# A change to a kernel

A Trainium2 kernel in raw Bass. Each change is traced through the code before it is run; then its result is given, and at the end why.

## The inputs

From the reference program:

~~~python
D_MODEL = 1024
BATCH = 1
SEQ = 256
DEPTH = 1
PLE_DIM = 256
GDN_HEADS = 4
GDN_DK = 128
GDN_DV = 128
CONV_WIDTH = 4
MLSTM_HEADS = 4
MLSTM_DQK = 64
MLSTM_DV = 128
CHUNK = 64
D_FF = -(-(8 * D_MODEL) // (3 * 256)) * 256
GDN_QK = GDN_HEADS * GDN_DK
GDN_V = GDN_HEADS * GDN_DV
ML_QK = MLSTM_HEADS * MLSTM_DQK
ML_V = MLSTM_HEADS * MLSTM_DV
IN_SIZES = (GDN_QK, GDN_QK, GDN_V, GDN_V, GDN_HEADS, GDN_HEADS,
            ML_QK, ML_QK, ML_V, ML_V, MLSTM_HEADS, MLSTM_HEADS,
            D_MODEL, D_MODEL)
IN_WIDTH = 2 * GDN_QK + 2 * GDN_V + 2 * GDN_HEADS + 2 * ML_QK + 2 * ML_V + 2 * MLSTM_HEADS + 2 * D_MODEL
CONV_CH = 2 * GDN_QK + GDN_V
NORM_EPS = 1e-6
DEPTH_2 = 2
N_MIXERS = 2
D_RNN = 128 * round(4 * D_MODEL / (3 * 128))
LRU_BLOCKS = 16
LRU_BLOCK = D_RNN // LRU_BLOCKS
LRU_C = 8.0
FOX_HEADS = 16
FOX_HEAD_DIM = D_MODEL // FOX_HEADS
QUERY_BLOCK = 128
PEER_HEADS = 8
PEER_KEYS = 128
PEER_EXPERTS = PEER_KEYS * PEER_KEYS
PEER_TOPK = 16
def setup_inputs(seed=0):
    out = dict(first_inputs(seed))
    for name, value in second_inputs(seed + 1).items():
        if name != "x":
            out[name + "_2"] = value
    return out
def setup_inputs(seed=0):
    import zlib
    import numpy as np
    out = dict(_drawn_inputs(seed))
    spreads = {}
    factors = {'gdn_norm': 2.963,
     'ml_i_bias': 64.0,
     'ml_norm': 3.13,
     'g_ple': 5.319,
     'l0_mix_norm_g_2': 3.135,
     'l0_lru_conv_b_2': 2.8,
     'l0_lru_ra_b_2': 8.0,
     'l0_lru_ri_b_2': 8.0,
     'l0_ffn_norm_g_2': 3.676,
     'l0_ffn_mod_b_2': 4.596,
     'l1_mix_norm_g_2': 8.0,
     'l1_mix_mod_b_2': 7.51,
     'l1_fox_q_norm_g_2': 8.0,
     'l1_fox_k_norm_g_2': 8.0,
     'l1_ffn_norm_g_2': 4.329,
     'l1_ffn_mod_b_2': 5.663}
    for name, (base, spread) in spreads.items():
        noise = np.random.default_rng([zlib.crc32(name.encode()), seed]).standard_normal(out[name].shape)
        drawn = base * np.exp(spread * noise) if base else spread * noise
        out[name] = __import__('jax').numpy.asarray(drawn.astype(out[name].dtype))
    for name, factor in factors.items():
        out[name] = (out[name] * factor).astype(out[name].dtype)
    return out
~~~

## The kernel

This version passes the check below. Parts that the changes do not touch are left out, as marked.

~~~python
from contextlib import ExitStack
import numpy as np
import concourse.bass as bass
from concourse import mybir
F32 = mybir.dt.float32
F32R = mybir.dt.float32r
U32 = mybir.dt.uint32
ACT = mybir.ActivationFunctionType
ALU = mybir.AluOpType
AX = mybir.AxisListType
P = 128
T = 256
TT = T // P
D = 1024
KD = D // P
EPS = 1e-6
# ... lines 17 to 19 left out
CUT = 3
SLOT = 1024
BANKS = 4
QKV_FIRST = 6
PLACED = 4
# ... lines 25 to 29 left out
GH = 4
FF = 2816
FFG = FF // P
BLK = 88
NBLK = 16
RT = NBLK * BLK // P
FH = 16
FE = 64
# ... lines 38 to 42 left out
MODS = 4
LATE_MODS = 2 * 24
STREAM = [
# ... lines 46 to 53 stand in the diff
    ("fox_out", 8, 1024, P, True),
    ("peer1_q", 16, 1024, P, True), ("peer1_keys", 2, 1024, P, False), ("peer1_experts", 2 * KEYS, 1024, P, True),
# ... lines 56 to 59 left out
    first, last = P * j // BLK * BLK, (P * j + P - 1) // BLK * BLK + BLK - 1
# ... lines 61 to 66 left out
for _name, _count, _w, _p, _cut in STREAM:
    TILE0[_name] = _n
    _n += _count
    if _cut:
        CUT0[_name] = _q
        _q += _count
_end = _q - 1
# ... lines 74 to 80 stand in the diff
CONSTS = [("ident", P), ("upper", P), ("ones", P), ("heads", P), ("iota", P), ("mask", 2 * P),
# ... lines 82 to 84 left out
for _name, _w in CONSTS:
# ... lines 86 to 95 left out
for _name, _w in VECS:
# ... lines 97 to 106 left out
class Steps:
    def __init__(self, eng, sem, own):
        self.eng, self.sem, self.own, self.count, self.last = eng, sem, own, {}, None
    def did(self, ins, name=None):
        if isinstance(name, tuple):
            self.last = name
        else:
            name = name or self.own
            self.count[name] = self.count.get(name, 0) + 1
            self.last = (name, self.count[name])
        ins.then_inc(self.sem(self.last[0]), 1)
    def settle(self):
        self.eng.wait_ge(self.sem(self.last[0]), self.last[1])
# ... lines 120 to 148 left out
def count_outs():
    at, n, stages = {}, 0, []
    def stage(name, count):
        nonlocal n
# ... lines 153 to 159 stand in the diff
    stage("mqk", 4)
    stage("mv", 4)
    stage("gz", 4)
    stage("mo", 4)
    stage("gates", 16)
# ... lines 165 to 186 stand in the diff
                    if name != "v":
# ... lines 188 to 190 left out
                elif kind not in ("values", "part"):
                    stage(f"fox_{kind}{i}", 1)
# ... lines 193 to 199 stand in the diff
for _name in OUT_STAGES:
    _kind = _name if _name in TWO_BANKS else _name.rstrip("0123456789")
    if _kind == "fox_sums":
        BANK_OF.append(2 + int(_name[8:]) % 2)
    elif _kind in OWN_BANK:
# ... lines 205 to 209 left out
def last_on(bank, n):
    return max(k for k in range(n + 1) if BANK_OF[k] == bank)
# ... lines 212 to 219 left out
for _name, _count in (("mv", 2), ("ffn_down", 2 * KD), ("lru_out", KD), ("peer0_experts", KEYS),
                      ("fox_v", 4), ("peer1_experts", KEYS)):
# ... lines 222 to 241 left out
def tile_used(name, i):
# ... lines 243 to 248 stand in the diff
        return "mod_tiles_added", 24 + i + 1
# ... lines 250 to 255 left out
        return ("outs", OUT0[f"fox_v{j // 2}"] + 2) if j % 2 else ("tiles_used", USED0["fox_v"] + j // 2 + 1)
# ... lines 257 to 263 left out
    if name == "lru_in":
        return "outs", lru_out_of("xg"[i % 2], i // 2) + 1
    if name == "qkv":
# ... lines 267 to 273 stand in the diff
    for name_, _, width, rows, _ in STREAM:
        if name_ == name:
            return rows, (P * DOWN[i % 3] if name == "ffn_down" else P * RECUR[i % 2] if name == "lru_out" else width)
EARLY_MODS = [("mod0", i) for i in range(24)] + [("mod1", i) for i in range(24)]
# ... lines 278 to 285 stand in the diff
assert _n == len(EARLY_MODS)
def late_mods_after(s):
    return list(range(s * LATE_MODS // KEYS, (s + 1) * LATE_MODS // KEYS))
def stage_tiles(name, count):
# ... lines 290 to 300 stand in the diff
            order += [own[KEYS + s]] + [("late_mods", i) for i in late_mods_after(s)]
# ... lines 302 to 311 left out
def build(nc, streams, xT, pT, consts, vecs, small_w, fox_f_w, lru_gate_w, out):
    with ExitStack() as ctx:
        sem = Signals(nc, ctx)
        def sb(name, shape, dt=F32):
            return ctx.enter_context(nc.sbuf_tensor(name, shape, dt))
# ... lines 317 to 325 left out
        rstd = sb("rstd", [P, T])
        mod = sb("mod", [P, 24 * MODS])
        modg = sb("modg", [P, KD * MODS])
        csilu = sb("csilu", [P, KD])
        lruc = sb("lruc", [P, 6, RT])
        tiny = sb("tiny", [P, 512])
# ... lines 332 to 334 left out
        with nc.sbuf_tensor("late_sums", [P, 4, SLOT], F32) as late_sums:
            pass
        hs = sb("hs", [P, 2, KD, T], F32R)
        wts = sb("wts", [P, 3, 2, T], F32R)
        mm = ctx.enter_context(nc.psum_tensor("mm", [P, BANKS, 512], F32))
        ms = ctx.enter_context(nc.psum_tensor("ms", [P, 4, 512], F32))
# ... lines 341 to 346 left out
        def v(name, a=None, b=None, p=P):
            lo, hi = VEC0[name]
            return vec[0:p, lo + (a or 0):(hi if b is None else lo + b)]
        ident, upper, ones, heads64, iota = cst("ident"), cst("upper"), cst("ones"), cst("heads"), cst("iota")
        free = [0]
        def area(n, at=None):
            a = free[0] if at is None else at
            free[0] = a + n
            assert free[0] <= KEYS * T
            return work[:, a:a + n]
        def parts(groups, at=None):
# ... lines 358 to 362 left out
        gz = area(GH * T).rearrange("p (j t) -> p j t", j=GH)
        mq = area(2 * T).rearrange("p (j t) -> p j t", j=2)
        mk = area(2 * T).rearrange("p (j t) -> p j t", j=2)
        mv = area(TT * 512).rearrange("p (c f) -> p c f", c=TT)
        mo = area(GH * T).rearrange("p (j t) -> p j t", j=GH)
        gates = area(16 * T).rearrange("p (j t) -> p j t", j=16)
# ... lines 369 to 393 left out
        mixs = parts(KD)
# ... lines 395 to 401 left out
        pleg = area(KD * T).rearrange("p (j t) -> p j t", j=KD)
        mod0_sums = area(3 * SLOT).rearrange("p (g n) -> p g n", g=3)
# ... lines 404 to 409 stand in the diff
        lt = area(RT * T).rearrange("p (j t) -> p j t", j=RT)
# ... lines 411 to 416 left out
        fys = parts(KD, 0)
# ... lines 418 to 453 left out
        hf = scratch[:, :].rearrange("p (j t) -> p j t", j=KD)
# ... lines 455 to 492 left out
        fnm = col(454, 6).rearrange("p (b c) -> p b c", b=3)
# ... lines 494 to 499 stand in the diff
            eng.wait_ge(sem("outs"), n + 1)
        def out_taken(eng, n):
            eng.wait_ge(sem(f"bank{BANK_OF[n]}_taken"), NTH[n])
        def taken(n):
            return f"bank{BANK_OF[n]}_taken", NTH[n]
# ... lines 505 to 511 stand in the diff
            sp_.dma_start(wfox[:, :, :], fox_f_w).then_inc(sem("wfox_loaded"), 16)
            sp_.dma_start(masks, consts[:, CON_KEPT:CONSTW]).then_inc(sem("masks_loaded"), 16)
            def load(n, which):
                w = which.shape[-1]
                sp_.dma_start(ring[:, n % RAW, 0:w], which).then_inc(sem(f"slot{n % RAW}_loaded"), 16)
            def load_one(n):
                name, i = TILES[n]
                src = streams[name]
                if n >= RAW:
                    what, value = raw_free(n - RAW)
                    sp_.wait_ge(sem(what), value)
# ... lines 523 to 531 left out
            while n < len(TILES):
# ... lines 533 to 535 left out
                if name.endswith("experts") and i == RAW - 1:
# ... lines 537 to 539 left out
                    with sp_.Fori(1, rounds) as r:
                        for j in range(RAW):
# ... lines 542 to 550 stand in the diff
            def bank(n):
                if NTH[n] > 1:
                    pe.wait_ge(sem(f"bank{BANK_OF[n]}_taken"), NTH[n] - 1)
                return mm[:, BANK_OF[n], :]
# ... lines 555 to 575 left out
            def group(dst, pairs, first=True):
                for i, (a, b) in enumerate(pairs):
# ... lines 578 to 593 stand in the diff
                        low_ready(q)
                    for k in range(KD):
                        if s_ != 1:
                            pe.wait_ge(sem("h_low" if b_ else "h_high"), KD * H_NORMS.index(i) + k + 1)
                        ins_ = pe.matmul(dst_, ws[k][a_], hs[:, b_, k, :], start=s_ == 0 and k == 0,
                                         stop=s_ == 2 and k == KD - 1, skip_group_check=True)
                return ins_
# ... lines 601 to 607 stand in the diff
                    q, wh, wl = parts_of(stage, t)
                    ws = [(wh[:, k * m:(k + 1) * m], wl[:, k * m:(k + 1) * m]) for k in range(rows)]
                    dst_ = bank(OUT0[stage] + t if out_of is None else out_of(t))[0:m, 0:T]
                    if t == 0 and after_norm is not None:
# ... lines 612 to 617 stand in the diff
                        q, wh, wl = parts_of(stage, 2 * p_ + half)
                        ws = [(wh[:, k * 256:(k + 1) * 256], wl[:, k * 256:(k + 1) * 256]) for k in range(4)]
                        for c in range(TT):
                            n_ = OUT0[stage] + 2 * p_ + c
                            acts = [(hs[:, 0, 4 * half + k, c * P:(c + 1) * P],
# ... lines 623 to 635 left out
            def sum_mods(which, dst_, name):
                pe.wait_ge(sem("mod_tiles_added"), 24 * (which + 1))
                sums_ = (mod0_sums, mod1_sums)[which]
                for i in range(24):
                    ins = pe.matmul(dst_[:, i:i + 1], sums_[:, i // KD, i % KD * P:(i % KD + 1) * P], ones[:, 0:1],
                                    start=True, stop=True, skip_group_check=True)
                S.did(ins, name)
            def sum_late_mods(groups_, dst_):
                for g in groups_:
                    pe.wait_ge(sem("late_mods_added"), KD * (g + 1))
                    for j in range(KD):
                        ins = pe.matmul(dst_[:, KD * g + j:KD * g + j + 1], late_sums[:, g % 4, j * P:(j + 1) * P],
                                        ones[:, 0:1], start=True, stop=True, skip_group_check=True)
                    ins.then_inc(sem("late_mods_summed"), 1)
            def across(dst_, column, first=True):
                return pe.matmul(dst_, column.to_broadcast([P, P]), ident, start=first, stop=True, skip_group_check=True)
# ... lines 652 to 658 stand in the diff
            dst = bank(OUT0["small"])
# ... lines 660 to 826 left out
            branch("branch_a", groups_of(oas))
# ... lines 828 to 835 stand in the diff
            for m in range(KD):
                dst = bank(OUT0["ffn_down"] + m)[:, 0:T]
                k0 = 0
                for i, rows in enumerate(DOWN):
                    q, wh, wl = parts_of("ffn_down", 3 * m + i)
                    ws = [(wh[:, k * P:(k + 1) * P], wl[:, k * P:(k + 1) * P]) for k in range(rows)]
# ... lines 842 to 858 stand in the diff
# ... lines 859 to 877 left out
            for m in range(KD):
                dst = bank(OUT0["lru_out"] + m)[:, 0:T]
                k0 = 0
                for half, rows in enumerate(RECUR):
# ... lines 882 to 885 left out
# ... lines 886 to 893 stand in the diff
# ... lines 894 to 966 left out
                if L == 0:
                    pe.wait_ge(sem("late_mods_taken"), 1)
                for b in range(4):
                    c, half = b % 2, b // 2
                    pe.wait_ge(sem(f"values{c}_out"), 2 * L + half + 1)
                    for j in range(4):
                        m = 4 * half + j
                        ins = pe.transpose(mm[:, m // 2, m % 2 * T + c * P:m % 2 * T + (c + 1) * P],
# ... lines 975 to 983 stand in the diff
                if kind_ != "v":
                    ws = [(wh[:, k * P:(k + 1) * P], wl[:, k * P:(k + 1) * P]) for k in range(KD)]
                    dst_ = bank(OUT0[f"fox_{kind_}{j}"])[:, 0:T]
# ... lines 987 to 1056 left out
                    fox_out_part(i, 0, 6)
# ... lines 1058 to 1082 stand in the diff
                    if i <= 2:
# ... lines 1084 to 1089 left out
            def ahead(stage, t, more=CUT - 1):
                end = min(CUT0[stage] + t + more, RUN_END[stage])
                while cuts_made[0] <= end:
                    q = cuts_made[0]
                    name, i = CUTS[q]
                    n_ = TILE_AT[name, i]
                    tile_ready(act, n_)
                    if q >= CUT:
                        what, value = cut_free(q - CUT)
                        act.wait_ge(sem(what), value)
                    rows, width = tile_shape(name, i)
                    act.activation(high[0:rows, q % CUT, 0:width], ring[0:rows, n_ % RAW, 0:width], ACT.Copy) \
                        .then_inc(sem("high_done"), 1)
                    cuts_made[0] += 1
            def evacuate(n, dst, func=ACT.Copy, m=P, width=T):
                out_ready(act, n)
                src = mm[0:m, BANK_OF[n], 0:width]
# ... lines 1107 to 1118 stand in the diff
                S.did(act.activation(cv[:, j, :], cv[:, j, :], ACT.Silu), "qkv_active")
# ... lines 1120 to 1198 left out
# ... lines 1199 to 1231 stand in the diff
                n = lru_out_of("ra", j)
                out_ready(act, n)
                S.did(act.activation(lr[:, j, :], mm[:, BANK_OF[n], 0:T], ACT.Sigmoid,
                                     bias=v("ra_b", j, j + 1)), taken(n))
# ... lines 1236 to 1241 left out
            act.wait_ge(sem("lru_rate"), 1)
# ... lines 1243 to 1259 left out
            for j in range(RT):
# ... lines 1261 to 1273 stand in the diff
                    ahead(f"peer{L}_q", j)
# ... lines 1275 to 1326 left out
                for half in range(2):
# ... lines 1328 to 1336 stand in the diff
                if kind in ("q", "k"):
                    n, at = OUT0[f"fox_{kind}{j}"], (2 * j + (kind == "k")) * T
# ... lines 1339 to 1406 left out
        def _(dve):
            S = Steps(dve, sem, "dve_step")
            def tt(out_, a, b, op, name=None):
                S.did(dve.tensor_tensor(out_, a, b, op), name)
            def ts(out_, a, s1, s2, op0, op1=None, name=None):
                S.did(dve.tensor_scalar(out_, a, s1, s2, op0, *([op1] if op1 is not None else [])), name)
            def stt(out_, a, s, b, op0, op1, name=None, **kw):
                S.did(dve.scalar_tensor_tensor(out=out_, in0=a, scalar=s, in1=b, op0=op0, op1=op1, **kw), name)
            def bank(n, m=P, width=T):
# ... lines 1416 to 1436 stand in the diff
                        S.settle()
                    hi_ = hs[:, 0, k, :].bitcast(F32)
                    if i <= 2:
                        tt(hs[:, 1, k, :], hf[:, k, :], hi_, ALU.subtract, "h_low")
                    else:
                        m = (i - 4) * 24 + k
                        stt(hs[:, 1, k, :], hf[:, k, :], mod[:, m:m + 1], hi_, ALU.add, ALU.subtract, "h_low")
            def cut_parts(high_, low_, src, name=None):
                S.settle()
# ... lines 1446 to 1451 stand in the diff
                src, dst = bank(n), cv[:, j, :]
# ... lines 1453 to 1626 left out
            def finish_mods(a_, b_, sums_, name):
                tt(mod[:, a_:b_], sums_, v("mod_b", a_, b_), ALU.add, name)
            def finish_gains(i):
                gains = modg[:, KD * i:KD * (i + 1)]
                S.settle()
                ts(gains, mod[:, 24 * i + 8:24 * i + 16], 1.0, None, ALU.add)
                S.settle()
                tt(gains, gains, v("norms2", KD * i, KD * (i + 1)), ALU.mult)
# ... lines 1635 to 1637 left out
            for j in range(8):
                n = OUT0["branch_b"] + j
                tt(gates[:, 8 + j, :], bank(n), gates[:, 8 + j, :], ALU.mult, taken(n))
# ... lines 1641 to 1660 stand in the diff
                    tile_ready(dve, n)
                    sums_, k = (mod0_sums if which == "mod0" else mod1_sums)[:, i // KD, :], i % KD
                    if k == 0:
                        ins = dve.tensor_scalar(sums_, ring[:, n % RAW, :], csilu[:, 0:1], None, ALU.mult)
                    else:
                        dve.wait_ge(sem("mod_tiles_added"), done)
# ... lines 1667 to 1674 stand in the diff
                tt(ffact[:, j % 2, :], src, up[:, j % 2, :], ALU.mult, taken(n))
                cut_parts(ffs_[:, 0, j, :], ffs_[:, 1, j, :], ffact[:, j % 2, :], "ffact_cut")
# ... lines 1677 to 1724 stand in the diff
                out_taken(dve, lru_out_of("ri", j))
# ... lines 1726 to 1757 left out
# ... lines 1758 to 1764 stand in the diff
# ... lines 1765 to 1808 left out
                def add_late_mod(m):
# ... lines 1810 to 1814 left out
                    if k == 0:
                        if g >= 4:
                            dve.wait_ge(sem("late_mods_summed"), g - 3)
                        ins = dve.tensor_scalar(sums_, ring[:, n % RAW, :], csilu[:, 0:1], None, ALU.mult)
                    else:
                        dve.wait_ge(sem("late_mods_added"), m)
                        ins = dve.scalar_tensor_tensor(out=sums_, in0=ring[:, n % RAW, :], scalar=csilu[:, k:k + 1],
                                                       in1=sums_, op0=ALU.mult, op1=ALU.add)
                    ins.then_inc(sem("late_mods_added"), 1)
# ... lines 1824 to 1837 left out
                for s_ in range(KEYS):
# ... lines 1839 to 1841 left out
                    if L == 0:
                        for m in late_mods_after(s_):
                            add_late_mod(m)
# ... lines 1845 to 1850 stand in the diff
                        .then_inc(sem("values0_out"), 1)
                for m in range(KD):
                    if m % 4 == 0:
# ... lines 1854 to 1865 stand in the diff
                if c or L:
# ... lines 1867 to 1910 left out
            def slot_weights(L, c):
# ... lines 1912 to 1917 left out
                tt(route[:, c, 2, :].rearrange("p (j k) -> p j k", j=PH), expo[:, c],
# ... lines 1919 to 1924 stand in the diff
                tt(ffz, src, v("fox_fb").unsqueeze(1).to_broadcast([P, TT, 16]), ALU.add, taken(n))
# ... lines 1926 to 2019 left out
    at = np.cumsum([0, 512, 512, 512, 512, 4, 4, 256, 256, 512, 512, 4, 4, 1024, 1024])
    gq, gk, gv, gz, gb, ga, mq, mk, mv, mo, mi, mf, ta, tb = (w_in[:, s:e] for s, e in zip(at[:-1], at[1:]))
# ... lines 2022 to 2031 left out
    s["mod0"], s["mod1"], s["late_mods"] = mod_tiles[0:24], mod_tiles[24:48], mod_tiles[48:96]
# ... lines 2033 to 2043 left out
    fox_in = {"q": columns(fox[:, 0:D]), "k": columns(fox[:, D:2 * D]), "v": columns(fox[:, 2 * D:3 * D], 4),
              "og": columns(fox[:, 3 * D + FH:])}
    s["fox_in"] = np.stack([fox_in[kind][j] for kind, j in FOX_TILES])
    s["fox_out"] = columns(a["l1_fox_out_w_2"])
    for L in range(2):
# ... lines 2049 to 2104 left out
~~~

## The check

Each version is built for the chip and then run in the instruction-level simulator with its race detector on. The run must end, and the outputs must be finite and agree with the reference within bounds. A version can fail by a data race, a semaphore race, a deadlock, NaN or inf, wrong values, a read of memory that it has not written, or a refusal by the build. The simulator fills memory that was never written with NaN and refuses most reads of bytes that still belong to an earlier tile. The race detector takes semaphore waits and drains, with what follows from them, as order. Queue order serves between TensorE's matmuls and transposes, except in the row-tile case below; on another engine it does not order a compute instruction's write after an earlier compute instruction's read, whatever the distance. It also counts as data races, when nothing orders them, two engines on one PSUM bank and 32-partition quadrant, reads included; two matmuls from different row tiles of one tiling mode into one bank and quadrant; and two Pool instructions in which different Q7 cores both read or both write the same 16 partitions, the cores being counted from each operand's start partition. A wait on an engine's compute instruction covers its earlier compute instructions. Most reads of SBUF or PSUM bytes last written under another tensor's name are refused, padding included.

## Change 1, to the kernel above

~~~diff
--- before.py
+++ after.py
@@ -46,8 +46,8 @@
     ("qkv", 12, 1024, P, True), ("mqk", 4, 1024, P, True), ("mv", 4, 1024, P, True), ("gz", 4, 1024, P, True),
     ("mo", 4, 1024, P, True), ("gates", 16, 1024, P, True),
     ("branch_a", 4, 1024, P, True), ("branch_b", 4, 1024, P, True), ("w_out", 8, 1024, P, True),
-    ("ffn_up", 2 * FFG, 1024, P, True), ("mod0", 24, 1024, P, False), ("ffn_down", 24, 1024, P, True), ("ple_gate", 8, 1024, P, True),
-    ("ple", 2, 1024, P, False), ("mod1", 24, 1024, P, False),
+    ("ffn_up", 2 * FFG, 1024, P, True), ("mod0", 24, 1024, P, False), ("ffn_down", 24, 1024, P, True), ("ple", 2, 1024, P, False), ("ple_gate", 8, 1024, P, True),
+    ("mod1", 24, 1024, P, False),
     ("lru_in", 2 * RT, 1024, P, True), ("lru_out", 2 * KD, 1024, P, True),
     ("peer0_q", 16, 1024, P, True), ("peer0_keys", 2, 1024, P, False), ("peer0_experts", 2 * KEYS, 1024, P, True),
     ("late_mods", LATE_MODS, 1024, P, False), ("fox_in", 32, 1024, P, True),
@@ -74,7 +74,7 @@
 for _name, _count, _w, _p, _cut in reversed(STREAM):
     if _cut:
         RUN_END[_name] = _end
-        if _name in ("ple_gate", "lru_in", "lru_out", "peer0_q"):
+        if _name in ("ple_gate", "lru_in", "lru_out"):
             _end = CUT0[_name] - 1
     elif _name in ("ple", "peer0_keys", "peer1_keys"):
         _end = min([CUT0[k] for k in CUT0 if TILE0[k] > TILE0[_name]]) - 1
@@ -153,7 +153,6 @@
         at[name] = n
         n += count
         stages.extend([name] * count)
-    stage("norm0", 1)
     stage("qkv", QKV_FIRST)
     stage("small", 1)
     stage("qkv_rest", 12 - QKV_FIRST)
@@ -165,22 +164,15 @@
     stage("branch_a", 8)
     stage("branch_b", 8)
     stage("w_out", 8)
-    stage("norm1", 1)
     stage("ffn_up", 2 * FFG)
     stage("ffn_down", 8)
-    stage("norm2", 1)
     stage("ple_gate", 8)
-    stage("ple", 8)
-    stage("norm3", 1)
-    stage("norm4", 1)
     stage("lru", 4 * RT)
     stage("lru_out", 8)
     for layer in range(2):
-        stage(f"norm{5 + 2 * layer}", 1)
         stage(f"peer{layer}_q", 16)
         stage(f"peer{layer}_scores", 8)
         if layer == 0:
-            stage("norm6", 1)
             for kind, i in fox_order():
                 if kind == "tile":
                     name, j = FOX_TILES[i]
@@ -193,7 +185,7 @@
             stage("fox_out", 8)
     return at, stages
 OUT0, OUT_STAGES = count_outs()
-TWO_BANKS = ("mqk", "mv", "gz", "mo", "gates", "fox_q", "fox_k", "fox_v", "fox_og", "fox_out")
+TWO_BANKS = ("w_out", "ffn_down", "ple_gate", "lru_out", "mqk", "mv", "gz", "mo", "gates", "fox_q", "fox_k", "fox_v", "fox_og", "fox_out")
 OWN_BANK = {"fox_small": 2, "fox_cum": 3, "fox_scores": 2, "fox_turn": 3}
 BANK_OF, NTH = [], []
 _last = -1
@@ -243,6 +235,8 @@
     if name.endswith("experts"):
         kind, s = expert_tile(i)
         return ("hidden_ready", KEYS * int(name[4]) + s + 1) if kind == "u" else ("tiles_used", USED0[name] + s + 1)
+    if name == "ple":
+        return "ple_ready", i + 1
     if name == "mod0":
         return "mod_tiles_added", i + 1
     if name == "mod1":
@@ -267,7 +261,7 @@
         return "outs", qkv_out(i) + 1
     if name.endswith("keys"):
         return "outs", OUT0[name.replace("keys", "scores")] + 6 + 2 * i
-    per_tile = {"branch_a": 2, "branch_b": 2, "ple": 4}.get(name, 1)
+    per_tile = {"branch_a": 2, "branch_b": 2}.get(name, 1)
     return "outs", OUT0[name] + per_tile * (i + 1)
 H_NORMS = (0, 1, 2, 4, 5, 6, 7)
 def tile_shape(name, i):
@@ -278,8 +272,7 @@
 def spread(count, places):
     return [[k for k in range(count) if k * places // count == p] for p in range(places)]
 MODS_BEHIND, _n = {}, 0
-for _name, _count, _places in (("ffn_up", 17, FFG), ("ffn_down", 12, KD), ("ple_gate", 12, KD), ("norm3", 4, 1),
-                               ("norm4", 3, 1)):
+for _name, _count, _places in (("w_out", 8, KD), ("ffn_up", 16, FFG), ("ffn_down", 12, KD), ("ple_gate", 12, KD)):
     for _p, _ks in enumerate(spread(_count, _places)):
         MODS_BEHIND[_name, _p] = EARLY_MODS[_n:_n + len(_ks)]
         _n += len(_ks)
@@ -290,11 +283,9 @@
     own = [(name, i) for i in range(count)]
     if name in ("mod0", "mod1", "late_mods"):
         return []
-    if name in ("ffn_up", "ffn_down", "ple_gate"):
-        tiles = {"ffn_up": 2, "ffn_down": 3, "ple_gate": 1}[name]
+    if name in ("w_out", "ffn_up", "ffn_down", "ple_gate"):
+        tiles = {"w_out": 1, "ffn_up": 2, "ffn_down": 3, "ple_gate": 1}[name]
         return [tile for p in range(count // tiles) for tile in own[tiles * p:tiles * (p + 1)] + MODS_BEHIND[name, p]]
-    if name == "lru_in":
-        return MODS_BEHIND["norm3", 0] + MODS_BEHIND["norm4", 0] + own
     if name == "peer0_experts":
         order = own[:KEYS]
         for s in range(KEYS):
@@ -404,6 +395,7 @@
         pTs = area(2 * T).rearrange("p (j t) -> p j t", j=2)
         mod1_sums = area(3 * SLOT).rearrange("p (g n) -> p g n", g=3)
         mod1_end = free[0]
+        final_rstd = area(T)
         lx = area(RT * (T + 4), 0).rearrange("p (j t) -> p j t", j=RT)
         lc = area(RT * T).rearrange("p (j t) -> p j t", j=RT)
         lg = area(RT * T).rearrange("p (j t) -> p j t", j=RT)
@@ -494,6 +486,10 @@
         fsum = col(460, 6).rearrange("p (b c) -> p b c", b=3)
         frs = col(466, 6).rearrange("p (b c) -> p b c", b=3)
         fqg = col(472, 1)
+        def norm_row(i):
+            return ms[:, 2, 0:T] if i == 6 else mm[:, 2, 0:T]
+        def ple_out(j):
+            return ms[:, j // 2, j % 2 * T:(j % 2 + 1) * T]
         def tile_ready(eng, n):
             eng.wait_ge(sem(f"slot{n % RAW}_loaded"), 16 * (n // RAW + 1))
         def out_ready(eng, n):
@@ -505,7 +501,8 @@
         block = ctx.enter_context(nc.Block())
         @block.sync
         def _(sp_):
-            sp_.dma_start(x[:, :, :], xT).then_inc(sem("x_loaded"), 16)
+            for c in range(4):
+                sp_.dma_start(x[:, 2 * c:2 * c + 2, :], xT[:, 2 * c:2 * c + 2, :]).then_inc(sem(f"x{c}_loaded"), 16)
             sp_.dma_start(vec[:, :], vecs).then_inc(sem("vec_loaded"), 16)
             sp_.dma_start(con[:, :], consts[:, 0:CON_KEPT]).then_inc(sem("con_loaded"), 16)
             sp_.dma_start(wsmall[:, :, :], small_w).then_inc(sem("wsmall_loaded"), 16)
@@ -542,9 +539,11 @@
                             sp_.wait_ge(sem(what), r * RAW + (value + j - RAW))
                             load(base + j, streams[name][bass.ds(r * RAW + j, 1), :, :].rearrange("a p w -> (a p) w"))
                     n = base + rounds * RAW
-            sp_.wait_ge(sem("x_done"), 8)
-            sp_.dma_start(out, x[:, :, :]).then_inc(sem("stored"), 16)
-            sp_.wait_ge(sem("stored"), 16)
+            for half in range(2):
+                sp_.wait_ge(sem("x_done"), half + 1)
+                sp_.dma_start(out[:, 4 * half:4 * half + 4, :], x[:, 4 * half:4 * half + 4, :]) \
+                    .then_inc(sem("stored"), 16)
+            sp_.wait_ge(sem("stored"), 32)
         @block.tensor
         def _(pe):
             S = Steps(pe, sem, "pe_step")
@@ -578,16 +577,25 @@
                     ins = pe.matmul(dst, a, b, start=first and i == 0, stop=i == len(pairs) - 1,
                                     skip_group_check=True)
                 return ins
-            def norm(i, shifted_):
-                n = OUT0[f"norm{i}"]
-                if i == 0:
-                    pe.wait_ge(sem("con_loaded"), 16)
-                dst_ = bank(n)[:, 0:T]
-                for k in range(KD):
-                    pe.wait_ge(sem("norm_squares"), KD * i + k + 1)
-                    ins = pe.matmul(dst_, ones, hf[:, k, :], start=k == 0, stop=k == KD - 1)
-                S.did(ins, "outs")
-                return i
+            def norm_sum(i, k):
+                at = H_NORMS.index(i)
+                pe.wait_ge(sem("norm_squares"), KD * at + k + 1)
+                ins = pe.matmul(norm_row(i), ones, hf[:, k, :], start=k == 0, stop=k == KD - 1, skip_group_check=True)
+                if i == 4:
+                    pe.wait_ge(sem("gained_squares"), k + 1)
+                    ins = pe.matmul(mm[:, 3, 0:T], ones, pleg[:, k, :], start=k == 0, stop=k == KD - 1,
+                                    skip_group_check=True)
+                if k == KD - 1:
+                    S.did(ins, "norm_sums")
+            def sum_behind(stage, i, t):
+                if t == 2:
+                    for b in (2, 3):
+                        out_taken(pe, last_on(b, OUT0[stage] - 1))
+                if t >= 2:
+                    norm_sum(i, t - 2)
+                if t == KD - 1:
+                    norm_sum(i, KD - 2)
+                    norm_sum(i, KD - 1)
             def first_product(dst_, q, ws, i):
                 for s_, (a_, b_) in enumerate(((0, 0), (1, 0), (0, 1))):
                     if s_ == 1:
@@ -601,7 +609,7 @@
             def groups_of(act_):
                 return [(act_[:, 0, k, :], act_[:, 1, k, :]) for k in range(act_.shape[2])]
             hgroups = groups_of(hs)
-            def dense(stage, tiles, acts=None, m=P, after_norm=None, first=0, out_of=None):
+            def dense(stage, tiles, acts=None, m=P, after_norm=None, first=0, out_of=None, norm=None):
                 acts = hgroups if acts is None else acts
                 rows = len(acts)
                 for t in range(first, tiles):
@@ -612,6 +620,8 @@
                         S.did(first_product(dst_, q, ws, after_norm), "outs")
                     else:
                         S.did(three_passes(dst_, q, ws, acts), "outs")
+                    if norm is not None:
+                        sum_behind(stage, norm, t)
             def dense_tokens(stage, pairs, first=0):
                 for p_ in range(first, pairs):
                     for half in range(2):
@@ -652,7 +662,9 @@
             def quarter(at, u):
                 return at[:, u // 4, (u % 4) * P:(u % 4 + 1) * P]
             low_banks, high_banks, free_banks = ms[:, 0:2, :], ms[:, 2:4, :], mm[:, 2:4, :]
-            norm(0, False)
+            pe.wait_ge(sem("con_loaded"), 16)
+            for k in range(KD):
+                norm_sum(0, k)
             dense("qkv", QKV_FIRST, after_norm=0, out_of=qkv_out)
             pe.wait_ge(sem("wsmall_loaded"), 16)
             pe.wait_ge(sem("h_scaled"), KD)
@@ -828,8 +840,7 @@
             pe.wait_ge(sem("ob_done"), 1)
             branch("branch_b", groups_of(obs))
             pe.wait_ge(sem("mixed"), KD)
-            dense("w_out", 8, groups_of(mixs))
-            norm(1, False)
+            dense("w_out", 8, groups_of(mixs), norm=1)
             dense("ffn_up", 2 * FFG, after_norm=1)
             pe.wait_ge(sem("ffact_cut"), FFG)
             acts = groups_of(ffs_)
@@ -842,17 +853,18 @@
                     ins = three_passes(dst, q, ws, acts[k0:k0 + rows], first=i == 0, last=i == len(DOWN) - 1)
                     S.did(ins, "outs") if i == len(DOWN) - 1 else ins.then_inc(sem("tiles_used"), 1)
                     k0 += rows
-            norm(2, False)
-            sum_mods(0, ms[:, 0], "mod0_summed")
-            dense("ple_gate", 8, after_norm=2)
+                sum_behind("ffn_down", 2, m)
             pe.wait_ge(sem("p_loaded"), 16)
             for t in range(2):
                 w = slot(TILE_AT["ple", t])
                 for b in range(4):
-                    S.did(group(bank(OUT0["ple"] + 4 * t + b)[:, 0:T],
-                                [(w[:, k * 512 + b * P:k * 512 + (b + 1) * P], pTs[:, k, :]) for k in range(2)]), "outs")
-            norm(3, False)
-            norm(4, True)
+                    ins = group(ple_out(4 * t + b),
+                                [(w[:, k * 512 + b * P:k * 512 + (b + 1) * P], pTs[:, k, :]) for k in range(2)])
+                ins.then_inc(sem("ple_ready"), 1)
+            sum_mods(0, mm[:, 3], "mod0_summed")
+            dense("ple_gate", 2, after_norm=2)
+            pe.wait_ge(sem("mod0_taken"), 1)
+            dense("ple_gate", 8, first=2, norm=4)
             pe.wait_ge(sem("lru_gates_loaded"), 16)
             def lru_gates(j):
                 ks = gate_inputs(j)
@@ -886,8 +898,8 @@
                     ins = three_passes(dst, q, ws, acts[k0:k0 + rows], first=half == 0, last=half == 1)
                     S.did(ins, "outs") if half == 1 else ins.then_inc(sem("tiles_used"), 1)
                     k0 += rows
+                sum_behind("lru_out", 5, m)
             def experts(L):
-                norm(5 + 2 * L, True)
                 dense(f"peer{L}_q", 16, after_norm=5 + 2 * L)
                 w = [slot(TILE_AT[f"peer{L}_keys", i]) for i in range(2)]
                 out_taken(pe, OUT0[f"peer{L}_q"] + 15)
@@ -975,9 +987,11 @@
                                            value_sums[:, c, m * P:(m + 1) * P], ident)
                     ins.then_inc(sem("values_turned"), 1)
                 if L == 0:
-                    sum_late_mods(range(4, 6), ms[:, 0])
+                    sum_late_mods([4], ms[:, 0])
+                    for k in range(KD):
+                        norm_sum(6, k)
+                    sum_late_mods([5], ms[:, 0])
             experts(0)
-            norm(6, True)
             def fox_tile(t):
                 q, wh, wl = parts_of("fox_in", t)
                 kind_, j = FOX_TILES[t]
@@ -1058,25 +1072,33 @@
             pe.wait_ge(sem("fox_y"), KD)
             for m in range(2):
                 S.did(fox_out_part(m, 6, KD), "outs")
-            dense("fox_out", 8, groups_of(fys), first=2)
+            dense("fox_out", 8, groups_of(fys), first=2, norm=7)
             experts(1)
         @block.scalar
         def _(act):
             S = Steps(act, sem, "act_step")
-            def squares(i, stage=None):
+            def square(i, k, stage=None):
                 if i == 0:
-                    act.wait_ge(sem("x_loaded"), 16)
+                    act.wait_ge(sem(f"x{k // 2}_loaded"), 16)
+                elif stage is not None:
+                    out_taken(act, OUT0[stage] + k)
                 else:
-                    out_ready(act, OUT0[f"norm{i - 1}"])
-                    if stage is None:
-                        act.wait_ge(sem("x_done"), i)
-                for k in range(KD):
-                    if stage is not None:
-                        out_taken(act, OUT0[stage] + k)
-                    S.did(act.activation(hf[:, k, :], x[:, k, :], ACT.Square), "norm_squares")
+                    act.wait_ge(sem("x_parts"), KD * (i == 6) + k + 1)
+                S.did(act.activation(hf[:, k, :], x[:, k, :], ACT.Square), "norm_squares")
+                if i == 4:
+                    S.did(act.activation(pleg[:, k, :], x[:, k, :], ACT.Square, scale=v("g_final", k, k + 1)),
+                          "gained_squares")
             def root(i):
-                act.wait_ge(sem("norm_inverse"), i + 1)
-                S.did(act.activation(rstd[:, :], rstd[:, :], ACT.Sqrt), "norm_rstd")
+                at = H_NORMS.index(i)
+                if i == 4:
+                    act.wait_ge(sem("norm_means"), 1)
+                    S.did(act.activation(rstd[:, :], rstd[:, :], ACT.Sqrt, scale=1.0 / D), "norm_root")
+                    S.did(act.activation(final_rstd, final_rstd, ACT.Sqrt), "final_root")
+                    return
+                if i == 0:
+                    act.wait_ge(sem("vec_loaded"), 16)
+                act.wait_ge(sem("norm_sums"), at + 1)
+                S.did(act.activation(rstd[:, :], norm_row(i), ACT.Sqrt, bias=v("eps"), scale=1.0 / D), "norm_root")
             def high_parts(i):
                 for k in range(KD):
                     act.wait_ge(sem("h_scaled"), KD * H_NORMS.index(i) + k + 1)
@@ -1107,12 +1129,14 @@
                 if len(dst.shape) == 3:
                     src = src.rearrange("p (j n) -> p j n", n=P)
                 S.did(act.activation(dst, src, func), taken(n))
-            squares(0)
+            for k in range(KD):
+                square(0, k)
+            root(0)
             ahead("qkv", 0)
-            root(0)
             high_parts(0)
-            act.wait_ge(sem("vec_loaded"), 16)
             S.did(act.activation(expa, v("a_log"), ACT.Exp), "expa_ready")
+            act.wait_ge(sem("nlam_ready"), 1)
+            S.did(act.activation(lruc[:, 1, :], lruc[:, 0, :], ACT.Exp), "lam_exp")
             S.did(act.activation(csilu[:, :], v("c"), ACT.Silu), "csilu_ready")
             def qkv_silu(j):
                 act.wait_ge(sem("conv_done"), j + 1)
@@ -1199,33 +1223,32 @@
             act.wait_ge(sem("head_inverse"), 2)
             S.did(act.activation(scratch[:, 1024:2048], scratch[:, 1024:2048], ACT.Sqrt), "head_rstd")
             gates_out(14, 16)
-            ahead("ffn_up", 0)
-            act.wait_ge(sem("x_done"), 1)
+            for k in range(KD):
+                ahead("w_out", min(k + 1, KD - 1))
+                square(1, k, "w_out")
+            root(1)
             act.dma_start(pTs, pT).then_inc(sem("p_loaded"), 16)
-            squares(1, "w_out")
-            root(1)
             high_parts(1)
             for j in range(FFG):
                 ahead("ffn_up", 2 * j)
                 if j >= 2:
                     out_taken(act, OUT0["ffn_up"] + 2 * (j - 2) + 1)
                 evacuate(OUT0["ffn_up"] + 2 * j, up[:, j % 2, :], ACT.Silu)
-            ahead("ffn_down", 23)
-            squares(2, "ffn_down")
+            for k in range(KD):
+                ahead("ffn_down", min(3 * k + 3, 23))
+                square(2, k, "ffn_down")
+            root(2)
             ahead("ple_gate", 0, 0)
-            root(2)
             high_parts(2)
             act.dma_start(lgw, lru_gate_w).then_inc(sem("lru_gates_loaded"), 16)
             for j in range(KD):
                 ahead("ple_gate", j)
                 evacuate(OUT0["ple_gate"] + j, pleg[:, j, :], ACT.Sigmoid)
-            squares(3)
-            root(3)
-            act.wait_ge(sem("nlam_ready"), 1)
-            S.did(act.activation(lruc[:, 1, :], lruc[:, 0, :], ACT.Exp), "lam_exp")
-            squares(4)
+                if j:
+                    square(4, j - 1)
+            square(4, KD - 1)
+            root(4)
             ahead("lru_in", 0, 0)
-            root(4)
             high_parts(4)
             act.wait_ge(sem("lru_pad_zero"), 1)
             def lru_act(j):
@@ -1261,13 +1284,12 @@
                 act.wait_ge(sem("lru_product"), j + 1)
                 S.did(act.activation(ys[:, 0, j, :], lt[:, j, :], ACT.Copy), "lru_high")
             def experts(L):
-                if L:
-                    ahead("peer1_q", 0)
-                else:
-                    ahead("lru_out", 2 * KD - 1)
-                squares(5 + 2 * L, "fox_out" if L else "lru_out")
-                if not L:
-                    ahead("peer0_q", 0, 0)
+                for k in range(KD):
+                    if L:
+                        ahead("fox_out", min(k + 1, KD - 1))
+                    else:
+                        ahead("lru_out", min(2 * k + 2, 2 * KD - 1))
+                    square(5 + 2 * L, k, "fox_out" if L else "lru_out")
                 root(5 + 2 * L)
                 high_parts(5 + 2 * L)
                 for j in range(16):
@@ -1328,9 +1350,12 @@
                     act.activation(value_sums[:, 1, half * 512:(half + 1) * 512], ms[:, 2 + half, :], ACT.Copy) \
                         .then_inc(sem("values1_out"), 1)
             experts(0)
-            ahead("fox_in", 0)
-            squares(6)
+            act.wait_ge(sem("values_turned"), 4)
+            for k in range(KD):
+                square(6, k)
             root(6)
+            ahead("fox_in", 0, 1)
+            act.wait_ge(sem("late_mods_summed"), 6)
             high_parts(6)
             def fox_out_of_tile(t):
                 kind, j = FOX_TILES[t]
@@ -1416,21 +1441,19 @@
                 out_ready(dve, n)
                 return mm[0:m, BANK_OF[n], 0:width]
             def norm(i, gain):
-                n = OUT0[f"norm{i}"]
-                src = bank(n)
+                at = H_NORMS.index(i)
                 if i >= 1:
                     S.settle()
-                ts(rstd[:, :], src, 1.0 / D, EPS, ALU.mult, ALU.add, taken(n))
-                S.settle()
-                S.did(dve.reciprocal(rstd[:, :], rstd[:, :]), "norm_inverse")
-                dve.wait_ge(sem("norm_rstd"), i + 1)
-                if i == 0:
-                    dve.wait_ge(sem("vec_loaded"), 16)
+                if i == 4:
+                    dve.wait_ge(sem("norm_sums"), at + 1)
+                    ts(final_rstd, norm_row(i), 1.0 / D, EPS, ALU.mult, ALU.add)
+                    S.settle()
+                    stt(rstd[:, :], final_rstd, D * EPS, mm[:, 3, 0:T], ALU.mult, ALU.add, "norm_means")
+                dve.wait_ge(sem("norm_root"), at + 1)
+                S.did(dve.reciprocal(rstd[:, :], rstd[:, :]))
+                S.settle()
                 for k in range(KD):
-                    dst, name = (x, "x_done" if k == KD - 1 else None) if i == 3 else (hf, "h_scaled")
-                    stt(dst[:, k, :], x[:, k, :], gain[:, k:k + 1], rstd[:, :], ALU.mult, ALU.mult, name)
-                if i == 3:
-                    return
+                    stt(hf[:, k, :], x[:, k, :], gain[:, k:k + 1], rstd[:, :], ALU.mult, ALU.mult, "h_scaled")
                 for k in range(KD):
                     dve.wait_ge(sem("h_high"), KD * H_NORMS.index(i) + k + 1)
                     if k == 0:
@@ -1446,6 +1469,13 @@
                 S.did(dve.tensor_copy(high_, src))
                 S.settle()
                 tt(low_, src, high_.bitcast(F32), ALU.subtract, name)
+            c0, c1, c2, c3, c4, c5 = (lruc[:, i, :] for i in range(6))
+            dve.wait_ge(sem("vec_loaded"), 16)
+            ts(c4, v("lam"), -1.0, None, ALU.mult)
+            S.settle()
+            tt(c0, c4, v("lam"), ALU.min, "nlam_ready")
+            ts(c4, c4, 0.0, None, ALU.max)
+            S.settle()
             norm(0, v("g_mix"))
             def conv(j):
                 n = qkv_out(j)
@@ -1641,20 +1671,42 @@
                 S.settle()
                 tt(gates[:, j, :], gates[:, j, :], gates[:, 8 + j, :], ALU.add)
                 cut_parts(mixs[:, 0, j, :], mixs[:, 1, j, :], gates[:, j, :], "mixed")
-            def residual(stage, gate=None, beside=None):
+            def lru_rate():
+                dve.wait_ge(sem("lam_exp"), 1)
+                S.settle()
+                ts(c2, c1, 2.0, None, ALU.add)
+                S.settle()
+                S.did(dve.reciprocal(c2, c2))
+                S.settle()
+                tt(c1, c1, c2, ALU.mult)
+                S.settle()
+                tt(c2, c1, c1, ALU.mult)
+                S.settle()
+                ts(c3, c2, 2.0 / 17, 2.0 / 15, ALU.mult, ALU.add)
+                for d in (13, 11, 9, 7, 5, 3, 1):
+                    S.settle()
+                    tt(c3, c3, c2, ALU.mult)
+                    S.settle()
+                    ts(c3, c3, 2.0 / d, None, ALU.add)
+                S.settle()
+                tt(c3, c3, c1, ALU.mult)
+                S.settle()
+                tt(c3, c3, c4, ALU.add)
+                S.settle()
+                ts(c5, c3, 4.0, None, ALU.mult, None, "lru_rate")
+            def residual(stage, gate=None, beside=None, scale=None):
                 for j in range(KD):
-                    if beside is not None:
-                        beside(j)
+                    if scale is not None:
+                        stt(x[:, j, :], x[:, j, :], scale[:, j:j + 1], final_rstd, ALU.mult, ALU.mult)
+                        S.settle()
                     n = OUT0[stage] + j
                     src = bank(n)
                     if gate is None:
                         tt(x[:, j, :], src, x[:, j, :], ALU.add, taken(n))
                     else:
                         stt(x[:, j, :], src, gate[:, j:j + 1], x[:, j, :], ALU.mult, ALU.add, taken(n))
-                S.settle()
-                S.did(dve.memset(tiny[:, 511:512], 0.0), "x_done")
-            residual("w_out")
-            norm(1, v("g_ffn"))
+                    if beside is not None:
+                        beside(j)
             def add_mods(name, place_=0):
                 for which, i in MODS_BEHIND[name, place_]:
                     n, done = TILE_AT[which, i], 24 * (which == "mod1") + i
@@ -1667,8 +1719,12 @@
                         ins = dve.scalar_tensor_tensor(out=sums_, in0=ring[:, n % RAW, :], scalar=csilu[:, k:k + 1],
                                                        in1=sums_, op0=ALU.mult, op1=ALU.add)
                     ins.then_inc(sem("mod_tiles_added"), 1)
+            residual("w_out", beside=lambda j: add_mods("w_out", j))
+            norm(1, v("g_ffn"))
             for j in range(FFG):
                 add_mods("ffn_up", j)
+                if j == 2:
+                    lru_rate()
                 out_taken(dve, OUT0["ffn_up"] + 2 * j)
                 n = OUT0["ffn_up"] + 2 * j + 1
                 src = bank(n)
@@ -1677,48 +1733,20 @@
             residual("ffn_down", beside=lambda j: add_mods("ffn_down", j))
             norm(2, v("g_ple"))
             dve.wait_ge(sem("mod0_summed"), 1)
-            finish_mods(0, 24, ms[:, 0, 0:24], "mod0_taken")
+            finish_mods(0, 24, mm[:, 3, 0:24], "mod0_taken")
             finish_gains(0)
+            S.settle()
+            tt(modg[:, 0:8], modg[:, 0:8], v("g_final"), ALU.mult)
+            dve.wait_ge(sem("ple_ready"), 2)
+            add_mods("ple_gate", 0)
             for j in range(KD):
-                add_mods("ple_gate", j)
-            for j in range(KD):
-                n = OUT0["ple"] + j
+                if j + 1 < KD:
+                    add_mods("ple_gate", j + 1)
                 out_taken(dve, OUT0["ple_gate"] + j)
-                src = bank(n)
-                tt(pleg[:, j, :], src, pleg[:, j, :], ALU.mult, taken(n))
-            S.settle()
-            tt(x[:, :, :], x[:, :, :], pleg, ALU.add, "x_done")
-            norm(3, v("g_final"))
-            add_mods("norm3")
-            c0, c1, c2, c3, c4, c5 = (lruc[:, i, :] for i in range(6))
-            ts(c4, v("lam"), -1.0, None, ALU.mult)
-            S.settle()
-            tt(c0, c4, v("lam"), ALU.min, "nlam_ready")
-            ts(c4, c4, 0.0, None, ALU.max)
-            dve.wait_ge(sem("lam_exp"), 1)
-            S.settle()
-            ts(c2, c1, 2.0, None, ALU.add)
-            S.settle()
-            S.did(dve.reciprocal(c2, c2))
-            S.settle()
-            tt(c1, c1, c2, ALU.mult)
-            S.settle()
-            tt(c2, c1, c1, ALU.mult)
-            S.settle()
-            ts(c3, c2, 2.0 / 17, 2.0 / 15, ALU.mult, ALU.add)
-            for d in (13, 11, 9, 7, 5, 3, 1):
-                S.settle()
-                tt(c3, c3, c2, ALU.mult)
-                S.settle()
-                ts(c3, c3, 2.0 / d, None, ALU.add)
-            S.settle()
-            tt(c3, c3, c1, ALU.mult)
-            S.settle()
-            tt(c3, c3, c4, ALU.add)
-            S.settle()
-            ts(c5, c3, 4.0, None, ALU.mult, None, "lru_rate")
+                tt(pleg[:, j, :], ple_out(j), pleg[:, j, :], ALU.mult)
+                S.settle()
+                tt(x[:, j, :], x[:, j, :], pleg[:, j, :], ALU.add, "x_parts")
             norm(4, modg[:, 0:8])
-            add_mods("norm4")
             S.did(dve.memset(lx[:, :, 0:3], 0.0), "lru_pad_zero")
             def lru_coefficients(j):
                 dve.wait_ge(sem("lru_tanh"), j + 1)
@@ -1758,7 +1786,10 @@
             dve.wait_ge(sem("mod1_summed"), 1)
             finish_mods(24, 48, ms[:, 1, 0:24], "mod1_taken")
             finish_gains(1)
-            residual("lru_out", mod[:, 16:24])
+            dve.wait_ge(sem("final_root"), 1)
+            S.did(dve.reciprocal(final_rstd, final_rstd))
+            S.settle()
+            residual("lru_out", mod[:, 16:24], scale=v("g_final"))
             def experts(L):
                 i = 1 + 2 * L
                 norm(5 + 2 * L, modg[:, 8 * i:8 * i + 8])
@@ -1845,6 +1876,7 @@
                         if s_ == LATE_SUMS_AFTER[3] + 3:
                             dve.wait_ge(sem("late_mods_summed"), 4)
                             finish_mods(48, 80, mm[:, 3, 0:32], "late_mods_taken")
+                            finish_gains(2)
                 dve.wait_ge(sem("tiles_used"), USED0[f"peer{L}_experts"] + KEYS)
                 for half in range(2):
                     dve.tensor_copy(value_sums[:, 0, half * 512:(half + 1) * 512], ms[:, half, :]) \
@@ -1854,12 +1886,7 @@
                         dve.wait_ge(sem("values_turned"), 4 * L + 2 * (m // 4) + 2)
                     g = mod[:, 24 * i + 16 + m:24 * i + 17 + m]
                     stt(x[:, m, :], mm[:, m // 2, (m % 2) * T:(m % 2 + 1) * T], g, x[:, m, :], ALU.mult, ALU.add,
-                        "x_done" if m == KD - 1 else None)
-                if L == 0:
-                    dve.wait_ge(sem("late_mods_summed"), 6)
-                    finish_mods(80, 96, ms[:, 0, 32:48], "late_mods_taken")
-                    finish_gains(2)
-                    finish_gains(3)
+                        "x_parts" if L == 0 else "x_done" if m % 4 == 3 else None)
             def route_tile(L, c):
                 for g in range(4):
                     out_taken(dve, OUT0[f"peer{L}_scores"] + 4 * c + g)
@@ -1919,6 +1946,9 @@
                    rsums.unsqueeze(2).to_broadcast([P, PH, 16]), ALU.mult, "routed")
             experts(0)
             norm(6, modg[:, 16:24])
+            dve.wait_ge(sem("late_mods_summed"), 6)
+            finish_mods(80, 96, ms[:, 0, 32:48], "late_mods_taken")
+            finish_gains(3)
             def fox_gates():
                 n = OUT0["fox_small0"]
                 src = bank(n, width=32).rearrange("p (c j) -> p c j", c=TT)
~~~

### Trace

1. Hunks in order.
- `STREAM`: "ple" moves ahead of "ple_gate".
- `RUN_END`: loses its peer0_q cut.
- `count_outs`: the norm and ple stages go.
- `TWO_BANKS`: gains w_out, ffn_down, ple_gate and lru_out.
- `tile_used`: gains "ple_ready".
- `MODS_BEHIND`: 8 + 16 + 12 + 12 tiles.
- New names: `final_rstd`, `norm_row` (mm bank 2, or ms bank 2 for norm 6), `ple_out` (all ms banks).
- DMA: x is loaded in four parts and stored in two halves.
- PE: `norm_sum` and `sum_behind`; mod0 sums go to mm bank 3.
- ACT: `square`, and `root` with Sqrt taken straight from PSUM.
- DVE: reciprocal after the root, `lru_rate` moved early, norms 3 and 4 fused, late finish_mods moved.

2. Do the norm rows collide with other users of mm bank 2? Norm 0 writes bank 2 before any qkv product. `first_product` waits on "h_high", which follows DVE's "h_scaled", which follows `dve.wait_ge(sem("norm_root"), at + 1)`. ACT's read is therefore over before PE reuses the bank. For norms 1, 2, 4, 5 and 7, `if t == 2: for b in (2, 3): out_taken(pe, last_on(b, OUT0[stage] - 1))` waits for the last earlier out on banks 2 and 3, and the stage itself is in `TWO_BANKS`. Only banks 0 and 1 are then touched by the stage. The Trainium skill's PSUM page counts two engines on one bank and quadrant as a collision; here the chain of waits separates them.

3. Does `sum_behind` deadlock with ACT's cuts? For w_out, trip k=0: `ahead("w_out", 1)` cuts up to tile 3, which needs tile 0's out. `square(1, 0)` then waits for tile 0 taken. PE waits for that square only after tile 2. Trip k=3 cuts to tile 6, needing tile 3; PE waits for square 3 after tile 5. At k=7 the limit is t=7, so cuts reach ffn_up 1, needing w_out 6. PE then sums 5, 6 and 7.
For ffn_down, k=0 cuts to 5, needing tile 2, which is out 0. At k=7 the run ends at `CUT0["ple_gate"] - 1`.
For lru_out, k=0 cuts to 4, needing tile 1, which is out 0. At k=7 cuts reach peer0_q 1, needing lru_out 14, which is marked by "tiles_used" in m=7.
For fox_out, k=0 cuts to 3, needing tile 0. The removed `ahead("peer1_q", 0)` formerly made those cuts. No cycle appears in these lines.

4. The counts. `H_NORMS` has seven entries, so norm 4 is index 3, with "norm_squares" 25..32, "norm_sums" 4 and "norm_root" 4. ACT emits one "norm_root" per norm, in the order 0, 1, 2, 4, 5, 6, 7. "x_parts" gets 8 from ple and 8 from experts(0), matching `KD * (i == 6) + k + 1`. "x_done" gets two, at m=3 and m=7; the store waits on 1 and 2, and "stored" on 32, the full sum. The mods total 48, so `assert _n == len(EARLY_MODS)` holds.

5. Is the fused norm the same arithmetic? With m the mean square of x and G the sum of (x·g_final)², the two norms give 1/sqrt(G/D + EPS·(m+EPS)). DVE forms `final_rstd` = m+EPS, then `stt(rstd, final_rstd, D * EPS, mm[:, 3, 0:T], mult, add)`; ACT takes Sqrt with scale 1/D. The gain is `modg[:, 0:8]` times g_final. Later `residual(..., scale=v("g_final"))` multiplies x by g_final and the reciprocal of the rooted `final_rstd`. This agrees. Each dependent DVE pair has `S.settle()` or a wait on ACT's root between.

6. The ple loop. PE writes ms banks 0 to 3, and DVE waits `sem("ple_ready"), 2` before reading. Two closed groups share a bank, so clearing bits harms nothing. At j=0 DVE adds the mods of places 0 and 1, waits for ACT's ple_gate 0, multiplies, settles and adds into x. ACT at j=1 evacuates tile 1, then `square(4, 0)` waits for "x_parts" 1. The write of pleg by "gained_squares" follows DVE's last read of that row. PE sums k=0 after tile 2. Bank 3 held the mod0 sums, and `pe.wait_ge(sem("mod0_taken"), 1)` stands before the norm writes it.

7. Norm 6. `late_sums` shares bytes with `hs` (4·1024·4 = 16384 bytes against 2·8·256·4 = 16384). PE reads `late_sums` for group 5 after the norm sums. `act.wait_ge(sem("late_mods_summed"), 6)` stands before `high_parts(6)`, so hs is not overwritten early. hf is written after `values_turned` 4 and its "x_parts". ms bank 2 was drained by "values1_out". The gain and shift use mod columns 48 to 63, completed by `finish_mods(48, 80)` and `finish_gains(2)` earlier. DVE now reads ms bank 0, columns 32 to 47, after norm 6; fox's first ms write is in left-out lines.

8. Start-up. lam is read after DVE's "vec_loaded". `root(0)` makes ACT wait for "vec_loaded" before `v("eps")` and a_log. "eps" must be in `VECS`, whose lines are left out. ACT waits all four x parts, and DVE inherits this through "norm_root". lam_exp waits "nlam_ready", with no loop back. `lru_rate` at j=2 waits "lam_exp", issued long before.

9. Space reuse. `mod0_sums` is now first written during w_out, only group 0 (8 tiles), while PE still reads `mixs`. The offsets of `mixs` and `pleg` depend on left-out lines 369 to 393 and 395 to 401. `final_rstd = area(T)` stands after `mod1_end = free[0]`, and must survive from norm 4 to the lru_out residual. If a left-out lru area starts at `mod1_end`, its bytes would be overwritten and the residual would be wrong. The printed areas lx to lt take 2860 + 3·2816 = 11308 columns from 0. The use of `mod1_end` is not printed, so this stays open.

10. Weighing. No printed wait is missing, and the counts and algebra close. The riskiest new accesses are the early `mod0_sums` writes and the long-lived `final_rstd`, neither of which a printed line closes. For the bank reuse behind earlier outs, `out_taken(pe, last_on(b, OUT0[stage] - 1))` closes the risk. The forecast is a pass, with wrong values from an overwritten `final_rstd` as the main alternative.

Verdict before the run: it passes the check (chance of passing: 64 in 100).

### Result

The version passed the check. It also gave the right result on a Trainium2 chip.

## Why change 1 passed

A near version failed with a data race:

~~~text
RaceCondition: Single-core race (core 0)
WRITE(hs) without proper synchronization with prior op READ(late_sums) which is PE instruction #9833, but this WRITE is only synchronized with PE instructions through #9832.
Prior Instruction I-12760 :  PE Matmult wait:S[late_mods_added]>=40 out=[dt.float32@ms_set+32:[[2048, 128], [1, 1]]] in=[dt.float32@con_set+256:[[896, 128], [1, 1]], dt.float32@late_sums_set:[[4096, 128], [1, 128]]] start_tensor_calc=True stop_tensor_calc=True tile_size=(128, 128) tile_position=(0, 0) 
[cut]
~~~

From that version to this one:

~~~diff
--- before.py
+++ after.py
@@ -988,7 +988,8 @@
                     ins.then_inc(sem("values_turned"), 1)
                 if L == 0:
+                    sum_late_mods([4], ms[:, 0])
                     for k in range(KD):
                         norm_sum(6, k)
-                    sum_late_mods(range(4, 6), ms[:, 0])
+                    sum_late_mods([5], ms[:, 0])
             experts(0)
             def fox_tile(t):
@@ -1355,4 +1356,5 @@
             root(6)
             ahead("fox_in", 0, 1)
+            act.wait_ge(sem("late_mods_summed"), 6)
             high_parts(6)
             def fox_out_of_tile(t):
~~~

`late_sums` was opened and closed just before `hs` and shares its bytes: 4·1024·4 = 16384 per partition, against 2·8·256·4 = 16384. PE must therefore finish its last reads of `late_sums` before ACT writes `hs` in `high_parts(6)`. That path runs norm sums, "norm_sums", `root(6)`, "norm_root", "h_scaled", and covers PE only through the last `norm_sum(6, k)`.

The near version put `sum_late_mods(range(4, 6), ms[:, 0])` after those sums. Its message names PE instruction #9833, a matmul waiting `late_mods_added`>=40 = 8·(4+1): the first read of group 4, with output column 32 = 8·4. The write was ordered only through #9832, likely the last norm matmul. The writer is not named; likely it is ACT's high part.

Here group 4 precedes the norm sums, so "norm_sums" covers it. Group 5 still follows them, and `act.wait_ge(sem("late_mods_summed"), 6)` before `high_parts(6)` holds the write until both groups end. DVE's low part follows through "h_high". The moved call without that wait would leave group 5 open (not run). The deciding rule is the check's: the race detector takes semaphore waits and drains, with what follows from them, as order. The shared bytes come from the code.

The trace in hindsight. Step 7 decided it: it found the shared 16384 bytes, saw group 5 read after the norm sums, and named the wait that closes it. The last step ranked `mod0_sums` and `final_rstd` as riskiest instead; both rested on left-out lines of the areas, as step 9 said. Step 8 left "eps" in `VECS` to left-out lines, and step 7 left fox's first `ms` write there. The passing result settles these doubts for this version: `final_rstd` survives to the residual, the early sums do no harm, and "eps" exists. The recounts agree: 25..32 for norm 4's squares, 48 mods, 11308 columns, columns 48 to 63 for the shift and gain.

To carry over. When a change moves a reduction ahead of or behind the reads of a buffer whose bytes a later tensor reuses, find the last PE instruction that the writer's waits really cover, and check that every read of the old tensor is at or before it or has a wait of its own.
